# A change to a kernel

A Trainium2 kernel in raw Bass. Each change is traced through the code before it is run; then its result is given, and at the end why.

## The inputs

From the reference program:

~~~python
D_MODEL = 2048
BATCH = 1
SEQ = 256
DEPTH = 4
CHUNK = 64
Q_BLOCK = 128
N_MIXERS = 3
N_A = (DEPTH + 2) // 3
N_B = (DEPTH + 1) // 3
N_C = DEPTH // 3
PLE_DIM = 256
ROPE_THETA = 10000.0
EPS = 1e-6
DA_HEAD_DIM = 128
DA_V_DIM = 2 * DA_HEAD_DIM
DA_HEADS = D_MODEL // DA_V_DIM
DA_WIDTH = DA_HEADS * DA_V_DIM
MLA_NOPE = 128
MLA_ROPE = 64
MLA_V = 128
MLA_HEADS = D_MODEL // MLA_V
MLA_Q_RANK = 512
MLA_KV_RANK = 512
MLA_WIDTH = MLA_HEADS * MLA_V
LRU_WIDTH = D_MODEL
LRU_BLOCKS = 8
LRU_BLOCK = LRU_WIDTH // LRU_BLOCKS
CONV_WIDTH = 4
LRU_C = 8.0
F32 = jnp.float32
DEPTH_2 = 2
N_A_LAYERS = DEPTH_2 // 2
N_B_LAYERS = DEPTH_2 - N_A_LAYERS
SSD_EXPAND = 2
SSD_D_INNER = SSD_EXPAND * D_MODEL
SSD_HEAD_DIM = 64
SSD_N_HEADS = SSD_D_INNER // SSD_HEAD_DIM
SSD_N_GROUPS = 8
SSD_HEADS_PER_GROUP = SSD_N_HEADS // SSD_N_GROUPS
SSD_D_STATE = 128
SSD_CONV_W = 4
SSD_CHUNK = 256
SSD_BC_DIM = SSD_N_GROUPS * SSD_D_STATE
SSD_CONV_DIM = SSD_D_INNER + 2 * SSD_BC_DIM
def setup_inputs(seed=0):
    out = dict(first_inputs(seed))
    for name, value in second_inputs(seed + 1).items():
        if name != "x":
            out[name + "_2"] = value
    return out
def setup_inputs(seed=0):
    import zlib
    import numpy as np
    out = dict(_drawn_inputs(seed))
    spreads = {}
    factors = {'a_lambda_k1': 5.25,
     'a_lambda_q2': 3.025,
     'b_cq_norm': 8.0,
     'b_ckv_norm': 8.0,
     'b_q_nope_norm': 8.0,
     'b_q_rope_norm': 8.0,
     'b_k_nope_norm': 8.0,
     'b_k_rope_norm': 8.0,
     'c_b_a': 41.33,
     'c_b_x': 8.0,
     'ple_norm': 3.669,
     'ada_b_2': 8.0,
     'ln_g_2': 3.936,
     'ln_b_2': 4.018,
     'a_conv_b_2': 8.0,
     'a_D_2': 64.0,
     'a_norm_g_2': 26.151}
    for name, (base, spread) in spreads.items():
        noise = np.random.default_rng([zlib.crc32(name.encode()), seed]).standard_normal(out[name].shape)
        drawn = base * np.exp(spread * noise) if base else spread * noise
        out[name] = __import__('jax').numpy.asarray(drawn.astype(out[name].dtype))
    for name, factor in factors.items():
        out[name] = (out[name] * factor).astype(out[name].dtype)
    return out
~~~

## The kernel

This version passes the check below. Parts that the changes do not touch are left out, as marked.

~~~python
from contextlib import ExitStack, contextmanager
import math
import numpy as np
import concourse.bass as bass
from concourse import mybir
F32 = mybir.dt.float32
F32R = mybir.dt.float32r
I32 = mybir.dt.int32
ALU = mybir.AluOpType
ACT = mybir.ActivationFunctionType
AX = mybir.AxisListType
MUL, ADD, SUB, MAX, MIN = ALU.mult, ALU.add, ALU.subtract, ALU.max, ALU.min
P = 128
SEQ = 256
D = 2048
DT = D // P
DEPTH = 4
SLOT = 16
HALF = SLOT // 2 * P
RAW, SPLIT = 4, 2
A_HEADS = 8
B_PAIRS = 8
# ... lines 23 to 25 left out
DIL_HEADS = 8
# ... lines 27 to 36 left out
VEC = {}
_at = 0
for _name, _n in VEC_PARTS:
    VEC[_name] = _at
# ... lines 41 to 80 left out
MAIN_AT, ADA_AT, LOADS = [], [], []
# ... lines 82 to 89 left out
    for first, scaled in ((0, 0), (243, 4 * A_HEADS + 1 + 5 * B_PAIRS)):
# ... lines 91 to 98 left out
        self.k, self.i, self.per, self.bank = {}, None, {}, 0
        self.counts, self.who = counts, who
    def at(self, name, more=0):
        k = self.k.get(name, 0) + more
        n = self.per.get(name, 0)
        if self.i is None or n == 0:
            return max(k, 0)
        return self.i * n + k
    def next(self, name, n=1):
        self.k[name] = self.k.get(name, 0) + n
        return self.at(name)
# ... lines 110 to 131 left out
def _program(nc, ctx, t, counts):
    def sb(name, shape, dt=F32):
        return ctx.enter_context(nc.sbuf_tensor(name, shape, dt))
    def sem(name):
        return ctx.enter_context(nc.semaphore(name))
    h = sb("h", [P, DT, SEQ])
    raw = [sb(f"w_raw{n}", [P, SLOT * P]) for n in range(RAW)]
    w_hi = [sb(f"w_hi{n}", [P, SLOT * P], F32R) for n in range(SPLIT)]
    w_lo = [sb(f"w_lo{n}", [P, SLOT * P], F32R) for n in range(SPLIT)]
    p_hi, p_lo = sb("p_hi", [P, DT, SEQ], F32R), sb("p_lo", [P, DT, SEQ], F32R)
    q_hi, q_lo = sb("q_hi", [P, DT, SEQ], F32R), sb("q_lo", [P, DT, SEQ], F32R)
    c_hi, c_lo = sb("c_hi", [P, 8, SEQ], F32R), sb("c_lo", [P, 8, SEQ], F32R)
# ... lines 144 to 147 left out
    rstd = sb("rstd", [P, SEQ])
    acc = sb("acc", [P, SEQ])
    sq = sb("sq", [P, 2, SEQ])
    rsn = sb("rsn", [P, 3, SEQ])
# ... lines 152 to 166 left out
    G = [ctx.enter_context(nc.psum_tensor(f"g{n}", [P, 512], F32)) for n in range(2)]
    bN = ctx.enter_context(nc.psum_tensor("norm_bank", [P, 512], F32))
    bR = ctx.enter_context(nc.psum_tensor("rope_bank", [P, 512], F32))
    bT = ctx.enter_context(nc.psum_tensor("turn_bank", [P, 512], F32))
    bS = [ctx.enter_context(nc.psum_tensor(f"score_bank{n}", [P, 512], F32)) for n in range(2)]
    bO = ctx.enter_context(nc.psum_tensor("out_bank", [P, 512], F32))
# ... lines 173 to 176 left out
    hi_ready, lo_ready = sem("hi_ready"), sem("lo_ready")
    half_used = sem("half_used")
    tile_done, tile_taken = sem("tile_done"), sem("tile_taken")
    x_hi, x_lo = sem("x_hi"), sem("x_lo")
    res_ready = sem("res_ready")
    squared, summed, out_summed = sem("squared"), sem("summed"), sem("out_summed")
    norm_summed, factor_ready = sem("norm_summed"), sem("factor_ready")
    rot_done, rot_read = sem("rot_done"), sem("rot_read")
    swapped = [sem("swapped0"), sem("swapped1")]
    scaled, cos_done, roped = sem("scaled"), sem("cos_done"), sem("roped")
    turn_done, turn_read = sem("turn_done"), sem("turn_read")
# ... lines 188 to 192 left out
    p_ready, p_hi_ready, proj_done = sem("p_ready"), sem("p_hi_ready"), sem("proj_done")
# ... lines 194 to 213 left out
    def K(name, n=None, rows=P):
        a = CON[name]
        w = dict(CONST_PARTS)[name] if n is None else n
        return con[0:rows, a:a + w]
# ... lines 218 to 220 left out
    at = 0
# ... lines 222 to 230 left out
    sm = view(at, 2, 384); at += 768
    pt = sm[:, 1]
    yo = view(at, 512); at += 512
# ... lines 234 to 240 stand in the diff
    bsk = view(7 * SEQ, 2, SEQ)
    b_pe = view(9 * SEQ, SEQ)
    b_t2 = view(10 * SEQ, SEQ)
# ... lines 244 to 278 left out
    d_q, d_k, d_v = view(0, 3, SEQ), view(3 * SEQ, 3, SEQ), view(6 * SEQ, 3, SEQ)
# ... lines 280 to 285 left out
    d_acc = [view((21 + n) * SEQ, SEQ) for n in range(2)]
    block = ctx.enter_context(nc.Block())
    @block.sync
    def _(sp):
# ... lines 290 to 297 left out
        def swap_until(body, step):
            while swaps and (swaps[0][0], 2) < (body, step):
                _, value, n = swaps.pop(0)
# ... lines 301 to 303 left out
        for n, (_, _, at) in enumerate(LOADS):
            if n >= RAW:
                kind, k, _ = LOADS[n - RAW]
# ... lines 307 to 322 left out
    def _(pe):
        c = Steps(counts, "pe")
        def slot():
            c.next("slot")
            pe.wait_ge(lo_ready, c.at("slot") * 2 + -1)
            return (c.k["slot"] - 1) % SPLIT
        def second_half():
            pe.wait_ge(lo_ready, c.at("slot") * 2)
        def tile(w, blocks, hi, lo, ks, fresh=False, arriving=0):
            pe.wait_ge(tile_taken, c.at("tile", 0 if fresh else -1))
            g = G[c.bank][:, 0:SEQ]
            c.bank ^= 1
            for n, (b, k) in enumerate(zip(blocks, ks)):
                if b == SLOT // 2:
                    second_half()
                if arriving == DT or arriving == 1 and n in (0, len(ks) - 2):
                    pe.wait_ge(x_lo, c.next("x") if arriving == DT else c.at("x", -1 if n == 0 else 0))
                wh, wl = w_hi[w][:, b * P:(b + 1) * P], w_lo[w][:, b * P:(b + 1) * P]
                pe.matmul(g, wh, hi[:, k], start=n == 0, stop=False)
                pe.matmul(g, wh, lo[:, k], start=False, stop=False)
                last = pe.matmul(g, wl, hi[:, k], start=False, stop=n == len(ks) - 1)
                if b == SLOT // 2 - 1 and len(ks) == SLOT:
# ... lines 345 to 355 stand in the diff
            pe.wait_ge(factor_ready, c.at("norm"))
            pe.wait_ge(sq_head, c.next("sq_head", 2))
            for n, s in enumerate(srcs):
# ... lines 359 to 366 stand in the diff
            pe.matmul(bR[:, 0:SEQ], swap, buf, start=True, stop=True).then_inc(rot_done, 1)
            c.next("rot")
        def turn(srcs, need, value):
            pe.wait_ge(turn_read, c.at("turn"))
            pe.wait_ge(need, value)
            for n, s in enumerate(srcs):
                last = pe.transpose(bT[:, n * P:(n + 1) * P], s, K("ident"))
            last.then_inc(turn_done, 1)
            c.next("turn")
        def square_tiles(hi, lo, arriving=0):
            w = slot()
            tile(w, range(SLOT), hi, lo, range(SLOT), arriving=arriving)
        def mod_columns(accs, fresh=False):
            q = c.next("mod") - 1
            pe.wait_ge(ada_used, 2 * q + 2)
            pe.wait_ge(tile_taken, c.at("tile", 0 if fresh else -1))
            a = accs[q % len(accs)]
# ... lines 384 to 394 stand in the diff
                    pe.matmul(g, wh, c_lo[:, k], start=False, stop=False)
                    last = pe.matmul(g, wl, c_hi[:, k], start=False, stop=k == 1)
                if n == 3:
# ... lines 398 to 429 stand in the diff
            pe.wait_ge(turn_read, c.at("turn"))
            pe.wait_ge(y_ready, c.at("mixed"))
            for e in range(2):
                o = bO[:, e * SEQ:(e + 1) * SEQ]
# ... lines 434 to 438 left out
        def a_norm_out():
            pe.wait_ge(turn_read, c.at("turn"))
            pe.wait_ge(out_summed, c.next("out_summed"))
            pe.matmul(bT[:, 0:SEQ], K("avg_256"), yo[:, 0:SEQ], start=True, stop=True).then_inc(norm_summed, 1)
            c.next("norm")
        def a_head(hi, lo, prev, first):
            for j in range(8):
# ... lines 446 to 450 left out
                if c.k["slot"] == 2:
                    pe.wait_ge(lam_in, 1)
                    pe.matmul(bS[0][:, 0:4], K("ones"), tiny[:, 0:4], start=True, stop=True).then_inc(lam_sum, 1)
# ... lines 454 to 463 left out
                if j == 7:
# ... lines 465 to 467 left out
                    for s in range(2):
                        q, k = qr[:, s], qr[:, 2 + s]
                        pe.matmul(bS[s][:, 0:P], q[:, 0:P], k[:, 0:P], start=True, stop=True)
                        pe.matmul(bS[s][:, P:3 * P], q[:, P:SEQ], k, start=True, stop=True).then_inc(scored, 1)
# ... lines 472 to 495 stand in the diff
            for n in range(3):
                tile(w, range(4 * n, 4 * n + 4), c_hi, c_lo, range(4), fresh=n == 0)
            w = slot()
            for n in range(4):
                tile(w, range(4 * n, 4 * n + 4), c_hi, c_lo, range(4, 8))
# ... lines 501 to 525 left out
        def b_turn_weights():
            turn([b_sm[:, 0, n * P:(n + 1) * P] for n in range(3)], weighted, c.next("weighted"))
            pe.wait_ge(rot_read, c.at("rot"))
# ... lines 529 to 532 left out
        def b_mix():
            pe.wait_ge(turn_read, c.at("turn"))
            pe.wait_ge(y_ready, c.at("mixed"))
            for s in range(2):
                o = bO[:, s * SEQ:(s + 1) * SEQ]
                pe.matmul(o, b_vtok[:, s, 0], b_sm[:, s, 0:SEQ], start=True, stop=False)
# ... lines 539 to 545 stand in the diff
                if n == 0:
                    model_norm()
                if n in (4, 8):
                    c.next("sq_head", 4)
                    norm(K("avg_512"), [b_csq[:, n - 4 + m] for m in range(4)], sq_head, c.k["sq_head"])
            norm(K("avg_64"), [bsq[:, 0]], sq_head, c.next("sq_head"))
            rotate(b_cs[:, 0], K("swap_64"))
            c.next("roped")
            pe.wait_ge(x_lo, c.next("x", 8))
# ... lines 555 to 572 stand in the diff
            if g:
                pe.wait_ge(group_read, 8 * g)
            else:
                pe.wait_ge(factor_ready, c.at("norm"))
            for n in range(8):
                if n == 4:
                    second_half()
                for e in range(2):
                    k = 4 * (g % 2) + 2 * (n // 4) + e
                    wh, wl = [a[w][:, (2 * n + e) * P:(2 * n + e + 1) * P] for a in (w_hi, w_lo)]
                    pe.matmul(group_tile(n), wh, c_hi[:, k], start=e == 0, stop=False)
                    pe.matmul(group_tile(n), wh, c_lo[:, k], start=False, stop=False)
                    last = pe.matmul(group_tile(n), wl, c_hi[:, k], start=False, stop=e == 1)
# ... lines 586 to 592 stand in the diff
                else:
# ... lines 594 to 604 stand in the diff
            for hh, bank in ((0, bR), (1, bS[1])):
                r, at = slice(64 * hh, 64 * hh + 64), CON["pick"] + 8 * g + 2 * m
                last = pe.matmul(bank[:, 0:SEQ], con[r, at:at + 1].to_broadcast([64, P]), s_ac[r], start=True, stop=True)
            last.then_inc(rows_done, 1)
        def s_out(m, turned):
            pe.wait_ge(m_ready, c.next("yd"))
            pe.wait_ge(turn_read, turned)
# ... lines 612 to 652 left out
        def s_project(i, tail=False):
            pe.wait_ge(x_lo, c.next("x", 2))
# ... lines 655 to 663 left out
        def norm_tile(n):
            if n == 0:
                pe.wait_ge(factor_ready, c.at("norm"))
            pe.wait_ge(ln_sq, c.next("ln"))
            if n >= 4:
                pe.matmul(bR[:, 0:SEQ], K("avg_model"), h[:, n], start=n == 4, stop=n == DT - 1)
            last = pe.matmul(bN[:, 0:SEQ], K("avg_model"), ln_c[:, n], start=n == 0, stop=n == DT - 1)
# ... lines 671 to 678 stand in the diff
                if 2 <= n < 6:
                    pe.wait_ge(tile_taken, c.at("tile", -2))
                    last = pe.matmul(bS[0][:, 0:SEQ], K("avg_512"), h[:, n - 2], start=n == 2, stop=n == 5)
                    if n == 5:
                        last.then_inc(ln_shift, 1)
                if n > 1:
                    for m in LN_TILES[n - 2]:
                        norm_tile(m)
            for m in LN_TILES[DT - 2] + LN_TILES[DT - 1]:
                norm_tile(m)
        def layer_s():
# ... lines 690 to 695 left out
            pe.wait_ge(x_lo, c.next("x", 2))
            norm_project(q_hi, q_lo, 8 * ((S_PAIRS - 1) % 2))
        def d_scores(g):
            pe.wait_ge(tile_taken, c.at("tile", -1))
            pe.wait_ge(score_read, c.at("score_read"))
            b = (bS[0], bS[1], bR)[g]
            q, k = d_q[:, g], d_k[:, g]
            pe.matmul(b[:, 0:P], q[:, 0:P], k[:, 0:P], start=True, stop=True)
            pe.matmul(b[:, P:3 * P], q[:, P:SEQ], k, start=True, stop=True).then_inc(scored, 1)
            if g == 2:
                c.next("score_read", 3)
        def d_turn_weights(g):
            turn([d_s[:, g, n * P:(n + 1) * P] for n in range(3)], weighted,
                 c.next("weighted") if g == 0 else c.at("weighted"))
        def d_turn_values(g):
            turn([d_v[:, g, 0:P], d_v[:, g, P:SEQ]], tile_taken, c.at("tile", -1))
        def d_mix():
            pe.wait_ge(turn_read, c.at("turn"))
            pe.wait_ge(y_ready, c.at("mixed", S_GROUPS))
            for g in range(3):
                pe.matmul(bO[:, 0:SEQ], d_vtok[:, g, 0], d_s[:, g, 0:SEQ], start=g == 0, stop=False)
                last = pe.matmul(bO[:, P:SEQ], d_vtok[:, g, 1], d_s[:, g, SEQ:384], start=False, stop=g == 2)
            last.then_inc(mixed, 1)
            c.next("mixed")
        def d_head(prev, first=False):
            for n in range(10):
                if first and n == 3:
                    pe.wait_ge(x_lo, c.next("x", DT))
# ... lines 724 to 734 left out
                if n == 7:
                    d_turn_values(0)
                if n in (8, 9):
                    d_turn_weights(n - 8)
        def layer_d():
# ... lines 740 to 761 stand in the diff
    def _(act):
        c = Steps(counts, "act")
        def link(ins):
            ins.then_inc(act_step, 1)
            act.wait_ge(act_step, c.next("act"))
        def hold(sem_, value):
            act.wait_ge(sem_, value)
# ... lines 769 to 775 left out
        def hi_ahead(half, ahead=2):
            k = c.k["slot"] + ahead - 1
            cols = slice(half * HALF, (half + 1) * HALF)
            if half == 0:
                act.wait_ge(landed[MAIN_AT[k] % RAW], (MAIN_AT[k] // RAW + 1) * 16)
            act.activation(w_hi[k % SPLIT][:, cols], raw[MAIN_AT[k] % RAW][:, cols], ACT.Copy).then_inc(hi_ready, 1)
        def factor_pair():
            act.wait_ge(factor_ready, c.at("norm"))
            act.wait_ge(norm_summed, c.next("norm"))
            link(act.activation(bN[:], bN[:], ACT.Ln, bias=K("eps_6")))
            act.activation(rsn.rearrange("p a b -> p (a b)")[:, 0:512], bN[:], ACT.Exp, scale=-0.5).then_inc(factor_ready, 1)
        def tick(tiles=1, read=False):
            c.next("slot")
            if tiles == 1:
                act.wait_ge(half_used, c.next("half"))
            else:
                act.wait_ge(tile_done, c.at("tile", (tiles + 1) // 2))
            hi_ahead(0)
            act.wait_ge(tile_done, c.next("tile", tiles))
            hi_ahead(1)
            if read:
                act.wait_ge(tile_taken, c.at("tile"))
        def tail(n, hi, gain, sem_, value, par):
            hold(sem_, value)
            act.activation(hi[:, n], h[:, n], ACT.Copy, scale=gain).then_inc(x_hi, 1)
# ... lines 801 to 816 stand in the diff
            link(act.activation(buf, buf, ACT.Ln, bias=1.0))
            act.activation(buf, buf, ACT.Exp, scale=-1.0).then_inc(sig_ready, 1)
            c.next("sig")
        def p_slot():
            c.next("slot")
            act.wait_ge(half_used, c.next("half"))
            hi_ahead(0)
            act.wait_ge(proj_done, c.next("proj"))
            hi_ahead(1)
        def gates(hi, gain_at, last):
            if last:
                act.wait_ge(mod_done, DT)
            for half in range(2):
                if half:
                    p_slot()
                def finish(j):
                    n = 8 * half + j
                    if last:
                        hold(res_ready, c.next("res"))
                        act.activation(hi[:, n], h[:, n], ACT.Identity, bias=mod[:, n:n + 1],
                                       scale=mod[:, DT + n:DT + n + 1]).then_inc(x_hi, 1)
                    else:
                        tail(n, hi, vec[:, gain_at + n:gain_at + n + 1], res_ready, c.next("res"), j % 2)
                for j in range(8):
                    c.next("slot")
                    act.wait_ge(half_used, c.next("half"))
                    hi_ahead(0)
                    if j:
                        finish(j - 1)
                    act.wait_ge(tile_done, c.next("tile"))
                    hi_ahead(1)
                    sigmoid(zg[:, j % 2], clamped, c.next("clamped"))
                finish(7)
        def out_and_gates(layer, x, y):
            a = VEC["ple_norm"] + layer * DT
            act.wait_ge(p_ready, c.at("p"))
            for i in range(0, 4):
# ... lines 854 to 860 stand in the diff
            act.activation(dst, src, ACT.Copy).then_inc(turn_read, 1)
        def a_square_out():
            act.wait_ge(mixed, c.next("mixed"))
            act.activation(yo, bO[:], ACT.Square).then_inc(mixed_read, 1)
# ... lines 865 to 875 left out
        def a_head(y, i, prev, first):
            for j in range(8):
# ... lines 878 to 882 left out
                if c.k["slot"] == 3:
                    act.wait_ge(lam_sum, 1)
                    act.activation(tiny[:, 4:8], bS[0][:, 0:4], ACT.Exp).then_inc(lam_exp, 1)
# ... lines 886 to 901 left out
        def layer_a(layer, x, y):
            factor(rstd[:])
            a_head(y, 0, False, True)
# ... lines 905 to 914 stand in the diff
            act.activation(dst, src, ACT.Square).then_inc(sq_head, 1)
        def b_y_hi(y, i):
            hold(y_ready, c.next("y"))
            act.activation(y[0][:, bass.ds(i * 2, 2), :], b_yo.rearrange("p (a b) -> p a b", a=2), ACT.Copy).then_inc(x_hi, 1)
        def b_turned():
            turned(b_sm[:, 0], bT[:, 0:384])
            turned(b_sm[:, 1], bR[:, 0:384])
        def b_pair(y, i, prev, p_of=None):
# ... lines 923 to 926 left out
            act.wait_ge(tile_done, c.at("tile", 2))
            hi_ahead(0)
            factor_pair()
            act.wait_ge(tile_done, c.next("tile", 4))
            hi_ahead(1)
            act.wait_ge(tile_taken, c.at("tile"))
# ... lines 933 to 954 left out
        def layer_b(layer, x, y):
            for n in range(9):
                tick_first = n == 0
                if tick_first:
                    factor(rstd[:])
                tick(read=True)
                if n < 8:
                    name = "b_cq_norm" if n < 4 else "b_ckv_norm"
                    act.activation(c_hi[:, n], b_cs[:, n % 2], ACT.Copy, scale=V(name, n % 4)).then_inc(x_hi, 1)
                    squares(b_csq[:, n], b_cs[:, n % 2])
                else:
                    squares(bsq[:, 0], b_cs[:, 0])
                if n == 4:
                    factor(b_rq)
            factor(b_rkv)
            factor(rsn[:, 0])
            b_pair(y, 0, False)
# ... lines 972 to 980 stand in the diff
            act.wait_ge(soft_in, c.next("soft"))
            act.activation(e, u, ACT.Exp, scale=-1.0).then_inc(soft_out, 1)
            act.wait_ge(soft_in, c.next("soft"))
            link(act.activation(l, u, ACT.Ln))
            act.activation(w, l, ACT.Exp, scale=-1.0).then_inc(soft_out, 1)
        def c_split(g):
            act.wait_ge(conv_done, 4 * (g + 1))
            act.activation(c_hi[:, 4 * (g % 2):4 * (g % 2) + 4], xc[:, 4 * g:4 * g + 4], ACT.Copy).then_inc(split_hi, 1)
        def c_sigmoid(buf, read):
# ... lines 990 to 993 left out
            act.activation(b, b, ACT.Exp, scale=-1.0).then_inc(gates_out, 1)
# ... lines 995 to 1008 left out
        def layer_c(layer, x, y):
# ... lines 1010 to 1093 left out
        def norm_project(w):
            def squares(n):
                for m in LN_TILES[n]:
                    act.wait_ge(ln_go, c.next("ln_go"))
                    act.activation(ln_c[:, m], h[:, m], ACT.Square).then_inc(ln_sq, 1)
            for s in range(8):
                c.next("slot")
                act.wait_ge(tile_done, c.next("tile"))
                hi_ahead(0)
                squares(2 * s)
                act.wait_ge(tile_done, c.next("tile"))
                hi_ahead(1)
                squares(2 * s + 1)
            act.wait_ge(norm_summed, c.next("norm"))
            act.activation(rsn[:, 0], bR[:, 0:SEQ], ACT.Square).then_inc(ln_square, 1)
            act.wait_ge(ln_var, w + 1)
            link(act.activation(rsn[:, 1], rsn[:, 1], ACT.Ln, bias=K("eps_5")))
            act.activation(rstd[:], rsn[:, 1], ACT.Exp, scale=-0.5).then_inc(factor_ready, 1)
# ... lines 1112 to 1196 left out
        link(act.activation(c_silu, c_silu, ACT.Exp, scale=-1.0))
        link(act.activation(c_silu, c_silu, ACT.Ln, bias=1.0))
        act.activation(c_silu, c_silu, ACT.Exp, scale=-1.0).then_inc(ada_z, 1)
        PQ = [(p_hi, p_lo), (q_hi, q_lo)]
        for layer in range(DEPTH):
# ... lines 1202 to 1211 left out
    def _(dve):
        c = Steps(counts, "dve")
        def link(ins):
            ins.then_inc(dve_step, 1)
            dve.wait_ge(dve_step, c.next("dve"))
        def lo_half(half, ahead=2):
            k = c.k["slot"] + ahead - 1
            cols = slice(half * HALF, (half + 1) * HALF)
            dve.wait_ge(hi_ready, c.at("slot", ahead) * 2 + (half - 1) if half == 0 else c.at("slot", ahead) * 2)
            dve.tensor_tensor(w_lo[k % SPLIT][:, cols], raw[MAIN_AT[k] % RAW][:, cols], w_hi[k % SPLIT][:, cols], SUB).then_inc(lo_ready, 1)
# ... lines 1222 to 1250 left out
        def take(columns=False):
            if columns:
                q = c.next("mod") - 1
                dve.wait_ge(ada_done, q + 1)
            dve.wait_ge(tile_done, c.next("tile"))
            g = G[c.bank][:, 0:SEQ]
            if columns:
                add = vec[:, VEC["ada_b"] + 2 * q:VEC["ada_b"] + 2 * q + 2]
                dve.tensor_tensor(mod[:, 2 * q:2 * q + 2], G[c.bank][:, SEQ:SEQ + 2], add, ADD).then_inc(mod_done, 1)
            c.bank ^= 1
            return g
# ... lines 1262 to 1278 left out
        def tail(n, x, gain):
            dve.wait_ge(x_hi, c.next("x"))
            dve.scalar_tensor_tensor(x[1][:, n], h[:, n], gain, x[0][:, n], MUL, SUB).then_inc(x_lo, 1)
        def factor():
            dve.wait_ge(factor_ready, c.next("norm"))
        def p_slot():
# ... lines 1285 to 1297 stand in the diff
                    dve.wait_ge(res_ready, c.next("res"))
                def low(j):
                    n = 8 * half + j
                    if last:
# ... lines 1302 to 1304 left out
                        dve.tensor_tensor(x[1][:, n], x1, x[0][:, n], SUB).then_inc(x_lo, 1)
                    else:
                        tail(n, x, vec[:, gain_at + n:gain_at + n + 1])
                for j in range(8):
                    begin()
                    g = take(columns=half == 0 and j == 2)
                    dve.tensor_tensor(zg[:, j % 2], g, rstd[:], MUL).then_inc(tile_taken, 1)
# ... lines 1312 to 1316 left out
        def out_and_gates(layer, x, y):
            a = VEC["ple_norm"] + layer * DT
            for i in range(0, 4):
# ... lines 1320 to 1333 stand in the diff
            link(dve.tensor_scalar(tiny[:, 14:16], tiny[:, 14:16], lam[:, j:j + 1], None, MUL))
            spans = ((0, P), (P, 384))
            for b, (u, v) in enumerate(spans):
# ... lines 1337 to 1359 left out
        def a_head(y, i, prev, first, jl):
            for j in range(8):
# ... lines 1362 to 1367 left out
                if j < 4:
                    dst = qs[:, j % 3]
                elif j < 6:
                    dst = vs[:, j - 4]
                else:
                    dst = gz[:, j - 6]
# ... lines 1374 to 1400 left out
                if j == 7:
                    a_silu(0)
                    for s in range(2):
                        dve.wait_ge(scored, c.next("scored"))
                        dve.scalar_tensor_tensor(sm[:, s], bS[s][:, 0:384], P ** -0.5, K("mask"), MUL, ADD).then_inc(score_read, 1)
# ... lines 1406 to 1410 left out
                if j in (2, 3, 6, 7):
                    ada_half([acc[:]], (j - 2) % 4)
        def layer_a(layer, x, y):
            jl = 0 if layer == 0 else 1
            a_head(y, 0, False, True, jl)
            split_p(layer)
            for i in range(1, A_HEADS):
# ... lines 1418 to 1425 stand in the diff
        def b_scale(buf, gain, fac):
            dve.scalar_tensor_tensor(buf, buf, gain, fac, MUL, MUL).then_inc(scaled, 1)
            c.next("scaled")
        def rope(dst, sin, other):
            dve.wait_ge(rot_done, c.next("rot"))
            dve.tensor_tensor(dst, bR[:, 0:SEQ], sin, MUL).then_inc(rot_read, 1)
            dve.wait_ge(rot_read, c.at("rot"))
            dve.wait_ge(cos_done, c.next("rope"))
            dve.tensor_tensor(dst, dst, other, ADD).then_inc(roped, 1)
        def b_finish():
# ... lines 1436 to 1440 left out
            dve.tensor_tensor(b_yo, bO[:], b_gz.rearrange("p a b -> p (a b)"), MUL).then_inc(y_ready, 1)
# ... lines 1442 to 1446 left out
        def b_pair(y, i, prev, p_of=None):
# ... lines 1448 to 1456 left out
            for n in range(4):
# ... lines 1458 to 1461 left out
                dst = bv[:, n // 2] if n % 2 else bk[:, n // 2]
# ... lines 1463 to 1506 left out
        def layer_b(layer, x, y):
            for n in range(9):
# ... lines 1509 to 1512 left out
                dve.tensor_tensor(b_cs[:, n % 2], g, rstd[:], MUL).then_inc(tile_taken, 1)
                lo_half(1)
                if n < 8:
                    name = "b_cq_norm" if n < 4 else "b_ckv_norm"
                    dve.wait_ge(x_hi, c.next("x"))
                    dve.scalar_tensor_tensor(c_lo[:, n], b_cs[:, n % 2], V(name, n % 4), c_hi[:, n], MUL, SUB).then_inc(x_lo, 1)
                    dve.wait_ge(x_lo, c.at("x"))
# ... lines 1520 to 1525 left out
            for i in range(1, B_PAIRS - 1):
                b_pair(y, i, True)
# ... lines 1528 to 1537 stand in the diff
            softplus_sum(e, u)
            softplus_end(z, e, u, w, l, out)
        def softplus_begin(z, u):
# ... lines 1541 to 1551 left out
        def c_split(g):
            dve.wait_ge(split_hi, g + 1)
            k = slice(4 * (g % 2), 4 * (g % 2) + 4)
            dve.tensor_tensor(c_lo[:, k], xc[:, 4 * g:4 * g + 4], c_hi[:, k], SUB).then_inc(split_lo, 1)
        def c_gates(g):
            dve.wait_ge(group_done, g + 1)
            for n in (0, 1, 4, 5, 2, 3, 6, 7):
                m = 2 * (n // 4) + n % 2
                bias = V("c_b_x" if n % 4 > 1 else "c_b_a", 4 * g + m)
                dst = (ig if n % 4 > 1 else rg)[:, m]
# ... lines 1562 to 1580 left out
        def layer_c(layer, x, y):
# ... lines 1582 to 1641 left out
        def s_conv(g, n):
            xb = s_xbp[:, n % 2]
            if n < 2:
                dst = s_bc[n]
                dve.wait_ge(cb_done, c.at("cb"))
                at = 32 + 8 * n + g
            else:
                dst = s_xv[n % 2]
# ... lines 1650 to 1676 left out
        def s_segments(g, m):
            dve.wait_ge(rows_done, c.next("rows"))
            for hh in range(2):
                bank = (bR, bS[1])[hh]
# ... lines 1681 to 1691 left out
        def s_y_lo(g):
            dve.wait_ge(x_hi, c.next("x"))
            four = slice(4 * (g % 4), 4 * (g % 4) + 4)
# ... lines 1695 to 1742 left out
        def project_tile(n, gate, columns=False):
# ... lines 1744 to 1783 left out
        def layer_s():
# ... lines 1785 to 1800 left out
            scale, gain = mod[:, 64:80], vec[:, VEC["ln_g"]:VEC["ln_g"] + DT]
# ... lines 1802 to 1848 left out
        def layer_d():
            for i in range(4):
                for j in range(4):
                    n = i * 4 + j
                    dve.wait_ge(x_hi, c.next("x"))
                    dve.tensor_tensor(p_lo[:, n], h[:, n], p_hi[:, n], SUB).then_inc(x_lo, 1)
            dve.wait_ge(x_lo, c.at("x"))
# ... lines 1856 to 1863 left out
            d_y_lo(DIL_HEADS - 1)
            dve.wait_ge(scaled_h, 2)
            for i in range(0, 2):
                for s in range(4):
# ... lines 1868 to 1874 stand in the diff
        dve.wait_ge(pos_in, 16)
        dve.wait_ge(tail_in, 16)
        link(dve.tensor_copy(cos_b[:], scratch[:, 0:SEQ].bitcast(I32)))
# ... lines 1878 to 1901 left out
        for layer in range(DEPTH):
# ... lines 1903 to 1912 left out
    def _(pool):
# ... lines 1914 to 1938 left out
        def gates(last):
            for half in range(2):
                for j in range(8):
                    c.next("tile")
                    clamp(zg[:, j % 2], zg[:, j % 2])
                    if j and not last:
                        add_squares(j - 1, half == 0 and j == 1)
                if not last:
                    add_squares(7, False)
        def out_and_gates(layer):
            if layer != 2:
                pool.wait_ge(ada_done, {0: 8, 1: 16, 3: 32}[layer])
            sixteen_squares(c.k["norm"])
            c.next("tile", DT)
            c.next("norm")
            c.k["model_norm"] = c.k["norm"]
            gates(layer == DEPTH - 1)
            if layer < DEPTH - 1:
                load_p(layer + 1)
# ... lines 1958 to 1972 left out
        def layer_a(layer):
            c.next("norm")
            a_head(False)
            for _ in range(1, A_HEADS):
                a_head(True)
            a_add_squares()
            c.next("norm", 5 * A_HEADS)
            c.next("turn")
            out_and_gates(layer)
# ... lines 1982 to 1991 left out
        def layer_b(layer):
            c.next("norm")
            c.next("tile", 9)
            pool.wait_ge(scaled, c.next("scaled"))
            cosine(b_cs[:, 0])
            b_pair(False)
            for _ in range(1, B_PAIRS):
                b_pair(True)
            c.next("norm", 3 + 3 * B_PAIRS)
            c.next("turn", 2)
            out_and_gates(layer)
        def layer_c(layer):
            c.next("norm")
            for kind, n in C_ORDER:
                if kind != "group":
                    c.next("tile")
                if kind == "z":
                    clamp(c_zc[n % 2], c_gz[:, n % 2])
            out_and_gates(layer)
# ... lines 2011 to 2070 left out
        for layer in range(DEPTH):
# ... lines 2072 to 2088 left out
def _ple_slots(w_out, w_gate, w_proj):
    proj = _slots(_blocks(w_proj).reshape(-1, P, P))
    gate = _square_slots(w_gate)
    return [proj[0:1], _square_slots(w_out), gate[0:8], proj[1:2], gate[8:16]]
def _layout(i):
    slots = []
    ada = i["ada_w_2"].reshape(2, 2, 8, P, 24, SEQ).transpose(0, 4, 1, 3, 2, 5).reshape(96, P, SLOT * P)
    for layer in range(DEPTH):
        j = layer // 3
        if layer in (0, 3):
# ... lines 2099 to 2103 left out
        if layer == 1:
# ... lines 2105 to 2112 left out
            for n in range(B_PAIRS):
                pad = np.zeros((4, P, P), np.float32)
                four = [_slots(np.concatenate([uq[n].reshape(12, P, P), pad])), _slots(ukv[n]),
# ... lines 2116 to 2149 left out
def _vectors(i):
    two = lambda v: np.concatenate([v, v])
# ... lines 2152 to 2256 left out
~~~

## The check

Each version is built for the chip and then run in the instruction-level simulator with its race detector on. The run must end, and the outputs must be finite and agree with the reference within bounds. A version can fail by a data race, a semaphore race, a deadlock, NaN or inf, wrong values, a read of memory that it has not written, or a refusal by the build. The simulator fills memory that was never written with NaN and refuses most reads of bytes that still belong to an earlier tile.

## Change 1, to the kernel above

~~~diff
--- before.py
+++ after.py
@@ -234,7 +234,10 @@
     zg = view(8 * SEQ, 2, SEQ)
     sg = view(10 * SEQ, 2, SEQ)
     p_raw = sq[:]
-    proj_banks = [[bS[0], bS[1], bR, bT], [bO, bS[0], bS[1], bR]]
+    proj_first = [[bR, bN, bS[0], bS[1]], [bS[0], bS[1], bR, bN], [bS[0], bS[1], bR, bN], [bR, bN, bS[0], bS[1]]]
+    def proj_tile(layer, half, n):
+        four = proj_first[layer]
+        return (([bO] + four[:3]) if half else four)[n // 2][:, n % 2 * SEQ:(n % 2 + 1) * SEQ]
     bq = view(0, 3, SEQ)
     bk = view(3 * SEQ, 2, SEQ)
     bv = view(5 * SEQ, 2, SEQ)
@@ -345,11 +348,11 @@
                     last.then_inc(half_used, 1)
             last.then_inc(tile_done, 1)
             c.next("tile")
-        def norm(mats, srcs, need, value):
+        def norm(mats, srcs, need, value, bank=bN):
             pe.wait_ge(factor_ready, c.at("norm"))
             pe.wait_ge(need, value)
             for n, s in enumerate(srcs):
-                last = pe.matmul(bN[:, 0:SEQ], mats, s, start=n == 0, stop=n == len(srcs) - 1)
+                last = pe.matmul(bank[:, 0:SEQ], mats, s, start=n == 0, stop=n == len(srcs) - 1)
             last.then_inc(norm_summed, 1)
             c.next("norm")
         def norm_pair(mats, srcs):
@@ -359,8 +362,8 @@
                 last = pe.matmul(bN[:, n * SEQ:(n + 1) * SEQ], mats, s, start=True, stop=True)
             last.then_inc(norm_summed, 1)
             c.next("norm")
-        def model_norm():
-            norm(K("avg_model"), [acc[:]], summed, c.next("sum", DT))
+        def model_norm(bank=bN):
+            norm(K("avg_model"), [acc[:]], summed, c.next("sum", DT), bank)
         def rotate(buf, swap, n=1):
             pe.wait_ge(rot_read, c.at("rot"))
             pe.wait_ge(scaled, c.next("scaled", n))
@@ -384,11 +387,34 @@
             for e in range(2):
                 last = pe.matmul(G[c.bank][:, SEQ + e:SEQ + e + 1], a[:, e * P:(e + 1) * P], K("ones", 1), start=True, stop=True)
             last.then_inc(ada_done, 1)
-        def proj_half(half, w, tiles):
+        def begin_out():
+            w, s = slot(), c.k["slot"]
+            return w, s, begin_tile()
+        def begin_tile():
+            c.next("tile")
+            pe.wait_ge(tile_taken, c.at("tile", -2))
+            g = G[c.bank][:, 0:SEQ]
+            c.bank ^= 1
+            return g
+        def part(begun, hi, lo, first, last, at=0, length=SLOT):
+            w, s, g = begun
+            for n in range(first, last):
+                b = at + n
+                if b == SLOT // 2:
+                    pe.wait_ge(lo_ready, 2 * s)
+                wh, wl = w_hi[w][:, b * P:(b + 1) * P], w_lo[w][:, b * P:(b + 1) * P]
+                pe.matmul(g, wh, hi[:, n], start=n == 0, stop=False)
+                pe.matmul(g, wh, lo[:, n], start=False, stop=False)
+                done = pe.matmul(g, wl, hi[:, n], start=False, stop=n == length - 1)
+                if b == SLOT // 2 - 1 and length == SLOT:
+                    done.then_inc(half_used, 1)
+            if last == length:
+                done.then_inc(tile_done, 1)
+        def proj_half(layer, half, w, tiles, s):
             for n in tiles:
                 if n == 4:
-                    second_half()
-                g = proj_banks[half][n // 2][:, n % 2 * SEQ:(n % 2 + 1) * SEQ]
+                    pe.wait_ge(lo_ready, 2 * s)
+                g = proj_tile(layer, half, n)
                 for k in range(2):
                     wh, wl = [x[w][:, (2 * n + k) * P:(2 * n + k + 1) * P] for x in (w_hi, w_lo)]
                     pe.matmul(g, wh, c_hi[:, k], start=k == 0, stop=False)
@@ -398,32 +424,29 @@
                     last.then_inc(half_used, 1)
             if n == 7:
                 last.then_inc(proj_done, 1)
-        def gates(hi, lo):
+        def gates(layer, hi, lo):
             for n in range(8):
                 square_tiles(hi, lo, arriving=DT if n == 0 else 0)
                 if n == 0:
-                    model_norm()
+                    pe.wait_ge(turn_read, c.at("turn"))
+                    model_norm(bT)
                 if n == 1:
                     mod_columns(ple_acc)
-            w = slot()
+            w, s = slot(), c.k["slot"]
             pe.wait_ge(y_ready, c.at("mixed"))
-            proj_half(1, w, (0, 1))
+            proj_half(layer, 1, w, (0, 1), s)
             for two in (2, 4, 6):
                 pe.wait_ge(res_ready, c.next("res", 2))
-                proj_half(1, w, (two, two + 1))
+                proj_half(layer, 1, w, (two, two + 1), s)
             c.next("res", 10)
             for n in range(8):
                 square_tiles(hi, lo)
-        def out_and_gates(y, x, fresh=False):
-            for n in range(4):
-                if n == 0 and fresh:
-                    pe.wait_ge(tile_taken, c.at("tile"))
-                square_tiles(*y, arriving=1 if n == 0 else 0)
-            for n in range(4, DT):
-                square_tiles(*y)
+        def out_and_gates(layer, y, x, begun):
+            for n in range(begun, DT):
+                square_tiles(*y, arriving=DT if n == 0 else 0)
                 if n in (5, 9, 13):
                     mod_columns(ple_acc)
-            gates(*x)
+            gates(layer, *x)
         def a_turn_weights():
             turn([sm[:, 0, 0:P], sm[:, 0, P:2 * P], sm[:, 0, 2 * P:3 * P]], weighted, c.next("weighted"))
         def a_mix():
@@ -472,24 +495,33 @@
                     c.next("score_read", 2)
                 if j == 1 and prev:
                     mod_columns([acc[:]])
-        def layer_a(x, y):
+        def layer_a(layer, x, y):
             hi, lo = x
             a_head(hi, lo, False, True)
             for n in range(1, A_HEADS):
                 a_head(hi, lo, True, False)
             pe.wait_ge(p_ready, c.next("p"))
-            w = slot()
+            w, s = slot(), c.k["slot"]
+            pe.wait_ge(factor_ready, c.at("norm"))
+            proj_half(layer, 0, w, range(4), s)
+            mod_columns([acc[:]])
+            out_0 = begin_out()
+            pe.wait_ge(x_lo, c.at("x", A_HEADS - 1))
+            part(out_0, *y, 0, 4)
             pe.wait_ge(score_read, c.at("score_read"))
-            pe.wait_ge(rot_read, c.at("rot"))
-            proj_half(0, w, range(6))
+            proj_half(layer, 0, w, range(4, 8), s)
+            part(out_0, *y, 4, 10)
             a_turn_weights()
+            part(out_0, *y, 10, 14)
             a_mix()
+            out_1 = begin_out()
+            part(out_1, *y, 0, 6)
             a_norm_out()
-            pe.wait_ge(factor_ready, c.at("norm"))
-            proj_half(0, w, (6, 7))
-            c.next("x", A_HEADS)
-            mod_columns([acc[:]])
-            out_and_gates(y, x)
+            part(out_1, *y, 6, 14)
+            pe.wait_ge(x_lo, c.next("x", A_HEADS))
+            part(out_0, *y, 14, DT)
+            part(out_1, *y, 14, DT)
+            out_and_gates(layer, y, x, 2)
         def b_pair(hi, lo, prev, columns=False):
             c.bank = 0
             w = slot()
@@ -539,7 +571,7 @@
                 last = pe.matmul(o[:, P:SEQ], b_vtok[:, s, 1], b_sm[:, s, SEQ:SEQ + P], start=False, stop=True)
             last.then_inc(mixed, 1)
             c.next("mixed")
-        def layer_b(x, y):
+        def layer_b(layer, x, y):
             hi, lo = x
             for n in range(9):
                 square_tiles(hi, lo, arriving=DT if n == 0 else 0)
@@ -555,18 +587,24 @@
             b_pair(hi, lo, False)
             for i in range(1, B_PAIRS):
                 b_pair(hi, lo, True, columns=i % 2 == 0)
-            c.bank = 0
             pe.wait_ge(p_ready, c.next("p"))
-            w = slot()
+            w, s = slot(), c.k["slot"]
+            out_0 = begin_out()
+            pe.wait_ge(x_lo, c.at("x", B_PAIRS - 1))
+            part(out_0, *y, 0, 7)
             pe.wait_ge(score_read, c.at("score_read"))
-            proj_half(0, w, range(4))
+            proj_half(layer, 0, w, range(4), s)
             b_turn_weights()
-            mod_columns([acc[:]], fresh=True)
+            mod_columns([acc[:]])
+            part(out_0, *y, 7, 10)
             b_mix()
             pe.wait_ge(turn_read, c.at("turn"))
-            proj_half(0, w, range(4, 8))
-            c.next("x", B_PAIRS)
-            out_and_gates(y, x, fresh=True)
+            pe.wait_ge(factor_ready, c.at("norm"))
+            proj_half(layer, 0, w, range(4, 8), s)
+            part(out_0, *y, 10, 14)
+            pe.wait_ge(x_lo, c.next("x", B_PAIRS))
+            part(out_0, *y, 14, DT)
+            out_and_gates(layer, y, x, 1)
         def c_group(g):
             w = slot()
             pe.wait_ge(split_lo, g + 1)
@@ -586,7 +624,7 @@
                 if n == 3:
                     last.then_inc(half_used, 1)
             last.then_inc(group_done, 1)
-        def layer_c(x, y):
+        def layer_c(layer, x, y):
             for s, (kind, n) in enumerate(C_ORDER):
                 if kind == "group":
                     c_group(n)
@@ -594,11 +632,10 @@
                     square_tiles(*x, arriving=DT if s == 0 else 0)
                 if s == 0:
                     model_norm()
-            c.next("x", DT)
             pe.wait_ge(p_ready, c.next("p"))
-            pe.wait_ge(x_lo, c.at("x", -2))
-            proj_half(0, slot(), range(8))
-            out_and_gates(y, x)
+            w, s = slot(), c.k["slot"]
+            proj_half(layer, 0, w, range(8), s)
+            out_and_gates(layer, y, x, 0)
         def s_rows(g, m):
             pe.wait_ge(dt_ready, 1)
             pe.wait_ge(rows_read, c.next("rows") - 1)
@@ -671,8 +708,8 @@
             if n == DT - 1:
                 last.then_inc(norm_summed, 1)
                 c.next("norm")
-        def norm_project(hi, lo, first):
-            for n in range(DT):
+        def norm_project(hi, lo, first, begun=0):
+            for n in range(begun, DT):
                 if n % 2 == 0:
                     w = slot()
                 tile(w, range(n % 2 * 8, n % 2 * 8 + 8), hi, lo, range(first, first + 8))
@@ -740,22 +777,32 @@
             d_head(False, first=True)
             for _ in range(1, DIL_HEADS):
                 d_head(True)
+            tile_0 = begin_out()
+            pe.wait_ge(x_lo, c.at("x", DIL_HEADS - 1))
+            part(tile_0, c_hi, c_lo, 0, 4, 0, 8)
             d_turn_weights(2)
+            part(tile_0, c_hi, c_lo, 4, 7, 0, 8)
             d_turn_values(1)
+            mod_columns(d_acc)
+            w, s, _ = tile_0
+            tile_1 = w, s, begin_tile()
+            part(tile_1, c_hi, c_lo, 0, 4, 8, 8)
             d_turn_values(2)
-            mod_columns(d_acc)
+            part(tile_1, c_hi, c_lo, 4, 7, 8, 8)
             d_mix()
             pe.wait_ge(x_lo, c.next("x", DIL_HEADS))
-            norm_project(c_hi, c_lo, 0)
+            part(tile_0, c_hi, c_lo, 7, 8, 0, 8)
+            part(tile_1, c_hi, c_lo, 7, 8, 8, 8)
+            norm_project(c_hi, c_lo, 0, 2)
         PQ = [(p_hi, p_lo), (q_hi, q_lo)]
         for layer in range(DEPTH):
             x, y = PQ[layer % 2], PQ[(layer + 1) % 2]
             if layer in (0, 3):
-                layer_a(x, y)
+                layer_a(layer, x, y)
             elif layer == 1:
-                layer_b(x, y)
+                layer_b(layer, x, y)
             else:
-                layer_c(x, y)
+                layer_c(layer, x, y)
         layer_s()
         layer_d()
     @block.scalar
@@ -801,16 +848,13 @@
             hold(summed, c.at("sum", -1))
             act.activation(sq[:, par], h[:, n], ACT.Square).then_inc(squared, 1)
             c.next("sum")
-        def factor(dst, eps="eps_6"):
+        def factor(dst, eps="eps_6", bank=bN):
             act.wait_ge(factor_ready, c.at("norm"))
             act.wait_ge(norm_summed, c.next("norm"))
-            link(act.activation(bN[:, SEQ:], bN[:, 0:SEQ], ACT.Ln, bias=K(eps)))
-            act.activation(dst, bN[:, SEQ:], ACT.Exp, scale=-0.5).then_inc(factor_ready, 1)
+            link(act.activation(bank[:, SEQ:], bank[:, 0:SEQ], ACT.Ln, bias=K(eps)))
+            act.activation(dst, bank[:, SEQ:], ACT.Exp, scale=-0.5).then_inc(factor_ready, 1)
         def factor_out():
-            act.wait_ge(factor_ready, c.at("norm"))
-            act.wait_ge(norm_summed, c.next("norm"))
-            link(act.activation(bT[:, SEQ:], bT[:, 0:SEQ], ACT.Ln, bias=K("eps_6")))
-            act.activation(rsn[:, 2], bT[:, SEQ:], ACT.Exp, scale=-0.5).then_inc(factor_ready, 1)
+            factor(rsn[:, 2], bank=bT)
         def sigmoid(buf, sem_, value):
             act.wait_ge(sem_, value)
             link(act.activation(buf, buf, ACT.Exp, scale=-1.0))
@@ -854,7 +898,7 @@
                 for j in range(4):
                     tick()
                     tail(i * 4 + j, x[0], vec[:, bass.ds(i * 4 + (a + j), 1)], tile_taken, c.at("tile"), j % 2)
-            factor(rstd[:])
+            factor(rstd[:], bank=bT)
             gates(y[0], VEC["norm_gain"] + (layer + 1) * DT, layer == DEPTH - 1)
         def turned(dst, src):
             act.wait_ge(turn_done, c.next("turn"))
@@ -905,10 +949,10 @@
             split_p(layer)
             for i in range(1, A_HEADS):
                 a_head(y, i, True, False)
+            p_slot()
             turned(pt, bT[:, 0:384])
             a_square_out()
             factor_out()
-            p_slot()
             a_y_hi(y, A_HEADS - 1)
             out_and_gates(layer, x, y)
         def squares(dst, src):
@@ -972,9 +1016,13 @@
             for i in range(1, B_PAIRS - 1):
                 b_pair(y, i, True)
             b_pair(y, B_PAIRS - 1, True, layer)
+            c.next("slot")
+            act.wait_ge(half_used, c.next("half"))
+            hi_ahead(0)
             b_turned()
-            p_slot()
             b_y_hi(y, B_PAIRS - 1)
+            act.wait_ge(proj_done, c.next("proj"))
+            hi_ahead(1)
             c.next("mixed", B_PAIRS)
             out_and_gates(layer, x, y)
         def softplus(e, u, w, l):
@@ -1285,13 +1333,13 @@
             c.next("slot")
             lo_half(0)
             lo_half(1)
-        def gates(x, gain_at, last):
+        def gates(layer, x, gain_at, last):
             for half in range(2):
                 if half:
                     p_slot()
                 def finish(j):
                     n = 8 * half + j
-                    proj = proj_banks[half][j // 2][:, j % 2 * SEQ:(j % 2 + 1) * SEQ]
+                    proj = proj_tile(layer, half, j)
                     dve.wait_ge(sig_ready, c.next("sig"))
                     link(dve.tensor_tensor(sg[:, j % 2], zg[:, j % 2], proj, MUL))
                     dve.tensor_tensor(h[:, n], h[:, n], sg[:, j % 2], ADD).then_inc(res_ready, 1)
@@ -1320,14 +1368,14 @@
                 for j in range(4):
                     n = i * 4 + j
                     begin()
-                    g = take(columns=n in (6, 10, 14) or n == 0 and layer != 2)
+                    g = take(columns=n in (6, 10, 14) or (n, layer) in ((0, 0), (1, 1), (0, 3)))
                     dve.tensor_tensor(h[:, n], g, h[:, n], ADD).then_inc(tile_taken, 1)
                     lo_half(1)
                     dve.wait_ge(tile_taken, c.at("tile"))
                     tail(n, x, vec[:, bass.ds(i * 4 + (a + j), 1)])
                     ada_half(ple_acc, j % 2)
             factor()
-            gates(y, VEC["norm_gain"] + (layer + 1) * DT, layer == DEPTH - 1)
+            gates(layer, y, VEC["norm_gain"] + (layer + 1) * DT, layer == DEPTH - 1)
         def a_weigh(j):
             dve.wait_ge(exped, c.next("exped"))
             link(dve.reciprocal(tiny[:, 12:16], tiny[:, 8:12]))
@@ -1418,8 +1466,8 @@
                 a_head(y, i, True, False, jl)
             a_silu(1)
             a_weigh(jl)
+            p_slot()
             a_finish(jl)
-            p_slot()
             a_y_lo(y, A_HEADS - 1)
             c.next("mixed", A_HEADS)
             out_and_gates(layer, x, y)
@@ -1528,10 +1576,11 @@
             b_pair(y, B_PAIRS - 1, True, layer)
             b_weigh()
             ada_half([acc[:]], 1)
-            c.bank = 0
-            p_slot()
+            c.next("slot")
+            lo_half(0)
             b_finish()
             b_y_lo(y, B_PAIRS - 1)
+            lo_half(1)
             out_and_gates(layer, x, y)
         def softplus(z, e, u, w, l, out):
             softplus_begin(z, u)
@@ -1868,7 +1917,7 @@
                     c.next("slot")
                     for e in range(2):
                         project_tile(i * 8 + (2 * s + e), mod[:, bass.ds(i * 8 + (80 + 2 * s + e), 1)],
-                                     columns=i == s == e == 0)
+                                     columns=i == s == 0 and e == 1)
                         norm_shift(i * 8 + 2 * s + e)
                         lo_half(e)
             layer_norm(1)
~~~

### Trace

1. The hunks, in order.
- `proj_banks` becomes `proj_first`/`proj_tile(layer, half, n)`: PSUM banks bR, bN, bS[0], bS[1], bO, chosen per layer.
- PE `norm` and `model_norm` take a bank.
- PE gains `begin_out`, `begin_tile` and `part`, which split a G-bank tile into pieces. They touch `tile`, `lo_ready`, `half_used` and `tile_done`.
- PE `gates` puts the model norm into bT after a `turn_read` wait. `out_and_gates` starts at tile `begun`.
- PE `layer_a` and `layer_b` interleave the output tiles with the last head's tail. `c.bank = 0` goes from layer_b.
- PE `layer_c` drops `c.next("x", DT)` and the wait at `c.at("x", -2)`.
- `norm_project` gains `begun`. The end of layer_d interleaves two tiles with turns, `mod_columns` and the mix.
- ACT: `factor` takes a bank, and `p_slot` moves or splits in layers a and b.
- DVE: `take(columns=...)` indices change, and `p_slot` moves or splits in the same way. Layer_d takes its columns at `e == 1`.

2. Projection banks. Layer 0, half 0 is bR, bN, bS[0], bS[1]; half 1 is bO, bR, bN, bS[0]. Half 1 writes tiles 2,3 after two `res_ready` counts, meaning half 0's tiles 0,1 in bR have been read. Tiles 4,5 go to bN after four counts and tiles 6,7 to bS[0] after six. Layer 1's list, bS[0], bS[1], bR, bN then bO, bS[0], bS[1], bR, shifts the same way. Half 0 holds bN during the gates, so the model norm must leave bN. `model_norm(bT)` and `factor(rstd[:], bank=bT)` both do. The earlier bT reader in layer_a is `factor_out`; its Exp increments `factor_ready`, which `norm` waits for at `c.at("norm")`. This closes.

3. `begin_tile` counts. Let T be the tiles counted so far. `tile()` waits for `tile_taken` at T-1 and counts afterwards. `begin_tile` counts first, to T+1, then waits at -2, again T-1. The tile that last used the same G bank is T-1, so the wait is right. After this call the PE's `tile` count includes a tile whose last matmul has not been issued. Every later `c.at("tile", -1)` has to be read with that in mind.

4. Layer_a. `mod_columns([acc[:]])` precedes `begin_out`, with count T: it waits for T-1 and writes columns 256 and 257 of the next tile's bank. DVE takes them at tile 0, `(0, 0)` and `(0, 3)`; this matches. `out_0` then raises the count to T+1. `out_1` raises it to T+2 and waits for T, the last head's tile; this is reachable. The turns here wait on `weighted`, and `a_mix` and `a_norm_out` wait on `turn_read`, `y_ready` and `out_summed`. None of these is a tile count. `out_0` reaches n = 7 in `part(out_0, *y, 4, 10)`, after the projection's n = 3, so `half_used` increments keep slot order.

5. Layer_a, moved reads. `part(out_0, *y, 0, 4)` follows `x_lo` at A_HEADS - 1 = 7, which covers y tiles 0..13; tiles 14 and 15 come after the full eight. The bR wait on `rot_read` is gone. Some lines of `a_head` before the last scores are left out, so this stays unsettled.

6. Layer_b. `out_0` takes bank b (count T+1). `mod_columns` then writes the other bank b', waiting at -1 = T, the last tile in b'; DVE takes it at `(1, 1)`. `half_used`: `part(0, 7)` stops at n = 6, `proj_half` gives slot s's increment at n = 3, then `part(7, 10)` gives slot s+1's. The order holds. Does DVE's `lo_half(0)` before `b_finish` close a cycle? It waits for `hi_ready`, ACT waits for `half_used` from `proj_half(range(4))`, and that needs `x_lo` of seven pairs and `score_read`, ahead of any need for `b_finish`. No cycle. `lo_half(1)` needs `proj_done`, for which PE needs `b_mix`, `turn_read` and `factor_ready`; `b_turned` precedes ACT's wait. No cycle either.

7. Layer_c. With begun = 0 the first tile has `arriving=DT`, taking sixteen `c.next("x")`; this replaces the dropped `c.next("x", DT)`, so totals agree. The dropped wait at -2 may have covered the last reads of the group tiles. The definition of `group_tile` and the order in `C_ORDER` are left out, so nothing is decided.

8. End of layer_d, by count. After the last `d_head`, let the count be T.
- `tile_0 = begin_out()`: count T+1, waits for T-1.
- `part(tile_0, c_hi, c_lo, 0, 4, 0, 8)`: length 8, last 4, so no `tile_done`.
- `d_turn_weights(2)`: waits on `weighted`.
- `part(tile_0, ..., 4, 7, 0, 8)`: last is 7, not 8, still no `tile_done`.
- `d_turn_values(1)`: its line is `turn([...], tile_taken, c.at("tile", -1))`, now T. Reachable, since all T head tiles were issued in full.
- `mod_columns(d_acc)`: waits for T and writes tile_1's bank, taken by DVE at `e == 1`. Fine.
- `tile_1 = w, s, begin_tile()`: count T+2, waits for T. Fine.
- `part(tile_1, c_hi, c_lo, 0, 4, 8, 8)`: waits for `lo_ready` at 2*s; no `tile_done`.
- `d_turn_values(2)`: waits for `tile_taken` at `c.at("tile", -1)` = T+1.

9. Who can bring `tile_taken` to T+1? The DVE does so when it takes tile_0, and `take` first runs `dve.wait_ge(tile_done, c.next("tile"))`, that is T+1. `tile_done` reaches T+1 only in `if last == length: done.then_inc(tile_done, 1)`. For tile_0 that is `part(tile_0, c_hi, c_lo, 7, 8, 0, 8)`, which the PE issues after `d_mix()` and so after the wait in step 8. The PE's stream waits for an increment that depends on its own later instruction. The Trainium skill's architecture page gives each engine its own instruction stream with its own program counter, so the PE cannot pass the wait.

10. Could `tile_taken` run ahead of the tile count? `tile(fresh=True)` uses `c.at("tile")` for "all taken", and ACT's `tick(read=True)` waits for `tile_taken` at the count it has just seen done. The two are one to one. Could `at` give a smaller number? With `self.i` None it returns k + more = T+2-1; within a counted loop the same k is only offset. Before the change the count at this call was T and the wait T-1, met by the ninth of the last head's ten tiles; the two early `begin` calls add two. The finding stands: a cycle on every schedule.

11. Remaining part of layer_d. `norm_project(c_hi, c_lo, 0, 2)` begins at n = 2 with a new slot, and tile_0 and tile_1 share one slot in blocks 0..7 and 8..15; this would match if reached.

12. Forecast. The certain fault is the PE's wait in `d_turn_values(2)` for T+1 taken tiles while tile T+1 is still unfinished. The doubts in steps 5 and 7 depend on lines left out, and would come earlier in time if they were real races. The expected first failure is a deadlock near the end of the kernel.

Verdict before the run: it deadlocks (chance of passing: 3 in 100).

### Result

The version deadlocked.

~~~text
DeadlockException: Deadlock detected!
simulate(): machine quiescent with 29 timeline(s) still parked — deadlock:
  core 0 I-1521: parked on SemWait { wait: SyncWait { sync_type: semaphore, id: 114, ant_name: Some("lo_ready"), wait_mode: sem_ge_imm, wait_value: Some(1074), wait_reg: None }, receive_overhead_ns: 0 }
  core 0 I-31200: parked on SemWait { wait: SyncWait { sync_type: semaphore, id: 117, ant_name: Some("tile_taken"), wait_mode: sem_ge_imm, wait_value: Some(595), wait_reg: None }, receive_overhead_ns: 29 }
  core 0 I-38352: parked on SemWait { wait: SyncWait { sync_type: semaphore, id: 133, ant_name: Some("turn_done"), wait_mode: sem_ge_imm, wait_value: Some(153), wait_reg: None }, receive_overhead_ns: 8 }
[cut]
~~~

## Trying a fix

Step 9 found this cycle. The message's `tile_taken` wait for 595 is likely step 8's T+1 in `d_turn_values(2)`; `turn_done` 153 is then likely ScalarE waiting for that turn. `lo_ready` 1074 belongs to I-1521; the list is cut. The repair must wait only for whole head tiles.

~~~diff
--- before.py
+++ after.py
@@ -745,6 +745,6 @@
             turn([d_s[:, g, n * P:(n + 1) * P] for n in range(3)], weighted,
                  c.next("weighted") if g == 0 else c.at("weighted"))
-        def d_turn_values(g):
-            turn([d_v[:, g, 0:P], d_v[:, g, P:SEQ]], tile_taken, c.at("tile", -1))
+        def d_turn_values(g, more=-1):
+            turn([d_v[:, g, 0:P], d_v[:, g, P:SEQ]], tile_taken, c.at("tile", more))
         def d_mix():
             pe.wait_ge(turn_read, c.at("turn"))
@@ -788,5 +788,5 @@
             tile_1 = w, s, begin_tile()
             part(tile_1, c_hi, c_lo, 0, 4, 8, 8)
-            d_turn_values(2)
+            d_turn_values(2, -2)
             part(tile_1, c_hi, c_lo, 4, 7, 8, 8)
             d_mix()
~~~

With `more=-2` the last turn waits for T, a count that `begin_tile` has already awaited for `tile_1`. It covers every head tile, so `d_v` stays protected, and `d_mix` and both `tile_done` increments become reachable. Other calls keep -1, and `d_turn_values(1)` already asks for T. No count or space changes. The remaining risk is a fault hidden in the tail, such as the earlier `mod_columns(d_acc)` or a race resting on left-out lines; a pass is likelier. Chance of passing: 80 in 100.

The patched version passed the check.

The pass confirms that the too-high count in `d_turn_values(2)` was what blocked the run; the patched version was not run on a chip. The patch cures the fault. It adds no order, since `begin_tile` had already waited for T, and gives up no overlap: both early tiles stay. The cause's readings of 595 and 153 rest on tile and turn counts in left-out lines. No other printed call needs the change.

## Why change 1 failed

The deciding rule is in the code: `begin_tile` counts a tile at its start, `tile()` only after its last matmul, so one relative wait means different tiles under each. Before the change no tile was begun early, and -1 meant T-1. A chip would hang too (not run): engines follow their own streams, and the Trainium skill's hang guide lists unsatisfiable semaphore waits as a cause.

The trace in hindsight. The forecast was right, and steps 8 and 9 decided it. Step 5 on the dropped `rot_read` wait and step 7 on the dropped `x_lo` wait rested on left-out lines, and step 7's idea of what the wait protected was a guess. Step 10's "ninth of the last head's ten tiles" rests partly on the left-out body of `d_head`. The patched version keeps both removals and passes, so the check raises neither; a simulator pass settles nothing about the chip.

To carry over. When a change splits a tile and counts it at its beginning, recompute every relative wait issued before its last part, and check that the awaited count does not need an instruction later in the same engine's stream.
